# A change to a kernel

A Trainium2 kernel in Tile for eight cores. Each change is traced through the code before it is run; then its result is given, and at the end why.

## The inputs

From the reference program:

~~~python
D_MODEL = 1024
BATCH = 1
SEQ = 256
DEPTH = 2
GRID_W = 64
CTX_LEN = 256
N_HEADS = 8
N_KV_HEADS = 2
HEAD_DIM = 64
GROUP = N_HEADS // N_KV_HEADS
WINDOW = 128
BLOCK = 128
ROPE_BASE = 10000.0
ROPE_FREQS = HEAD_DIM // 4
CONF_W = 256
CONF_K = 31
SC_W = 256
SC_K = 3
FN_W = 256
FN_GROUPS = 4
FN_GROUP_W = FN_W // FN_GROUPS
N_BRANCH = 4
Q_W = N_HEADS * HEAD_DIM
KV_W = N_KV_HEADS * HEAD_DIM
IN_SIZES = (Q_W, KV_W, KV_W, 2 * CONF_W, SC_W, SC_W, SC_W, FN_W, N_BRANCH * D_MODEL)
IN_W = Q_W + 2 * KV_W + 2 * CONF_W + 3 * SC_W + FN_W + N_BRANCH * D_MODEL
D_FF = 2816
FFN_K = 3
EPS = 1e-6
NEG_INF = -1e30
kernel_name = "hybrid_parallel_mixer_dit_block"
_drawn_inputs = setup_float32
def setup_float32(seed: int = 0) -> dict:
    key = jax.random.key(0)
    ks = jax.random.split(key, 25)
    D = D_MODEL
    def nrm(k, shape, s):
        return jax.random.normal(k, shape, jnp.float32) * s
    return {
        "x": nrm(ks[0], (BATCH, SEQ, D), 1.0),
        "c": nrm(ks[1], (BATCH, D), 1.0),
        "ctx": nrm(ks[2], (BATCH, CTX_LEN, D), 1.0),
        "c_ctx": nrm(ks[3], (D,), 1.0),
        "w_ada": nrm(ks[4], (DEPTH, D, 6 * D), 0.5 * D ** -0.5),
        "b_ada": nrm(ks[5], (DEPTH, 6 * D), 0.02),
        "g_mix": 1.0 + nrm(ks[6], (DEPTH, D), 0.02),
        "w_in": nrm(ks[7], (DEPTH, D, IN_W), D ** -0.5),
        "attn_sink": nrm(ks[8], (DEPTH, N_HEADS), 1.0),
        "conf_dw_w": nrm(ks[9], (DEPTH, CONF_K, CONF_W), CONF_K ** -0.5),
        "conf_dw_b": nrm(ks[10], (DEPTH, CONF_W), 0.02),
        "conf_ln_g": 1.0 + nrm(ks[11], (DEPTH, CONF_W), 0.02),
        "conf_ln_b": nrm(ks[12], (DEPTH, CONF_W), 0.02),
        "sc_w": nrm(ks[13], (DEPTH, SC_K, SC_W), SC_K ** -0.5),
        "w_br_attn": nrm(ks[14], (DEPTH, Q_W, D), Q_W ** -0.5),
        "w_br_conf": nrm(ks[15], (DEPTH, CONF_W, D), CONF_W ** -0.5),
        "w_br_sconv": nrm(ks[16], (DEPTH, SC_W, D), SC_W ** -0.5),
        "w_br_fourier": nrm(ks[17], (DEPTH, FN_W, D), FN_W ** -0.5),
        "w_out": nrm(ks[18], (DEPTH, D, D), D ** -0.5),
        "g_ffn": 1.0 + nrm(ks[19], (DEPTH, D), 0.02),
        "w_up": nrm(ks[20], (DEPTH, D, 2 * D_FF), D ** -0.5),
        "ffn_dw_w": nrm(ks[21], (DEPTH, FFN_K, D_FF), FFN_K ** -0.5),
        "ffn_dw_b": nrm(ks[22], (DEPTH, D_FF), 0.02),
        "w_down": nrm(ks[23], (DEPTH, D_FF, D), D_FF ** -0.5),
        "g_final": 1.0 + nrm(ks[24], (D,), 0.02),
    }
def setup_float32(seed=0):
    import zlib
    import numpy as np
    out = dict(_drawn_inputs(seed))
    spreads = {}
    factors = {'ctx': 3.307,
     'g_mix': 4.827,
     'attn_sink': 8.0,
     'conf_dw_b': 64.0,
     'conf_ln_g': 200.0,
     'conf_ln_b': 200.0,
     'g_ffn': 20.199,
     'ffn_dw_b': 29.533,
     'g_final': 23.077}
    for name, (base, spread) in spreads.items():
        noise = np.random.default_rng([zlib.crc32(name.encode()), seed]).standard_normal(out[name].shape)
        drawn = base * np.exp(spread * noise) if base else spread * noise
        out[name] = __import__('jax').numpy.asarray(drawn.astype(out[name].dtype))
    for name, factor in factors.items():
        out[name] = (out[name] * factor).astype(out[name].dtype)
    return out
def setup_inputs():
    return {k: jnp.asarray(v).astype(jnp.bfloat16) for k, v in setup_float32(0).items()}
~~~

## The kernel

This version passes the check below. Parts that the changes do not touch are left out, as marked.

~~~python
import numpy as np
import ml_dtypes
from concourse import mybir
import concourse.bass as bass
bf = mybir.dt.bfloat16
f32 = mybir.dt.float32
i32 = mybir.dt.int32
AF = mybir.ActivationFunctionType
ALU = mybir.AluOpType
AX = mybir.AxisListType
E8 = ("core_a", "core_b", "hbm")
G = [list(range(8))]
EPS = 1e-6
C, X = 0, 1
def input_shard_spec():
    return {
        "c": (None, E8),
        "c_ctx": (E8,),
        "w_ada": (None, E8, None),
        "conf_dw_w": (None, None, E8),
        "conf_dw_b": (None, E8),
        "sc_w": (None, None, E8),
# ... lines 23 to 32 left out
def const_tables():
    p = np.arange(128)
    ident = np.eye(128)
    perm = np.zeros((128, 128))
    for m in range(128):
        if m % 32 < 16:
            perm[m + 16, m] = -1.0
        else:
            perm[m - 16, m] = 1.0
    q, k = p[:, None], p[None, :]
# ... lines 43 to 54 left out
    shared = np.concatenate(
        [ident, perm, mask0, mask1, rep, np.cos(ang), np.sin(ang), ct, st], axis=1
    )
    c = np.arange(64)
    per = np.zeros((8, 128, 72))
    for r in range(8):
        per[r, :, r] = 1.0
        a = 2 * np.pi * ((c[:, None] * (32 * (r % 2) + np.arange(32))[None, :]) % 64) / 64.0
        per[r, 0:64, 8:40] = np.cos(a) / 8.0
        per[r, 0:64, 40:72] = -np.sin(a) / 8.0
    return shared.astype(ml_dtypes.bfloat16), per.astype(ml_dtypes.bfloat16)
def kernel(tc, ins, outs):
    nc = tc.nc
    V, S, PE, GP, SP = nc.vector, nc.scalar, nc.tensor, nc.gpsimd, nc.sync
    sh_np, per_np = const_tables()
    sh_dram = nc.inline_tensor(sh_np, name="shared_consts")
    per_dram = nc.inline_tensor(per_np.reshape(8 * 128, 72), name="per_core_consts")
    pid = SP.partition_id()
    from contextlib import ExitStack
    with ExitStack() as es:
        W = es.enter_context(tc.sbuf_pool(name="weights", bufs=1))
        A = es.enter_context(tc.sbuf_pool(name="acts", bufs=1))
        T2 = es.enter_context(tc.sbuf_pool(name="temps", bufs=2))
        PS = es.enter_context(tc.psum_pool(name="psmm", bufs=4))
        PQ = es.enter_context(tc.psum_pool(name="pssm", bufs=4))
        uid = [0]
        def nm(base):
            uid[0] += 1
            return f"{base}{uid[0]}"
        def wt(shape, dt=bf, base="w", tag=None):
            n = nm(base)
            return W.tile(shape, dt, name=n, tag=tag if tag is not None else n)
        BUFS = {"h": 4, "yrc": 2, "yrs": 2, "yrf": 2, "yra": 2, "gate": 4, "ex8": 5, "pd": 1,
                "sr": 3, "us": 2, "ysc": 2, "yfn": 2, "ya": 2, "vt": 3, "qT": 2, "kT": 3, "m": 2, "gd": 2,
                "xsnd": 2, "msnd": 2, "ssnd": 2, "yconf": 2, "rb": 2, "s2": 2, "rs": 3}
        def at(shape, dt=bf, base="a"):
            n = nm(base)
            if base in BUFS:
                return A.tile(shape, dt, name=n, tag=base, bufs=BUFS[base])
            return A.tile(shape, dt, name=n, tag=n)
        ONE = ("mg1", "mg2", "mg12", "cxc", "csq", "dg", "gl", "xsq")
        def tt_(shape, dt, tag):
            return T2.tile(shape, dt, name=nm(tag), tag=tag, bufs=1 if tag in ONE else 2)
        def psum():
            return PS.tile([128, 512], f32, name=nm("ps"), tag="mm")
        def psq():
            return PQ.tile([128, 512], f32, name=nm("pq"), tag="sm")
        def load(out, in_):
            return SP.dma_start(out=out, in_=in_)
        def loada(out, in_):
            return S.dma_start(out=out, in_=in_)
        ccol = wt([128, 2])
        load(ccol[:, 0:1], ins["c"].rearrange("o p -> p o"))
        loada(ccol[:, 1:2], ins["c_ctx"].rearrange("(p o) -> p o", o=1))
        xt = [at([128, 2, 1024], bf, "h") for _ in range(2)]
        xo = [at([128, 2, 128], bf, "xo") for _ in range(2)]
        src = [ins["ctx"][0], ins["x"][0]]
        cst = wt([128, 2080])
        ident = cst[:, 0:128]
        ada0 = wt([128, 2048], tag="big2")
        loada(xt[X][:], src[X].rearrange("(t p) d -> p t d", p=128))
        load(cst[:, 0:128], sh_dram[:, 0:128])
        load(ada0[:], ins["w_ada"][0][:, 0:2048])
        loada(xt[C][:], src[C].rearrange("(t p) d -> p t d", p=128))
        perm = cst[:, 128:256]
        masks = [cst[:, 256:384], cst[:, 384:512]]
        rep = cst[:, 512:544]
        cosr = cst[:, 544:800]
        sinr = cst[:, 800:1056]
        ct = cst[:, 1056:1568].rearrange("p (k t) -> p k t", k=2)
        st = cst[:, 1568:2080].rearrange("p (k t) -> p k t", k=2)
        rows_b = wt([96, 128])
        load(rows_b[:], ins["b_ada"].rearrange("l (i p) -> (l i) p", p=128))
        rows_g = wt([16, 128])
        rows_a = wt([24, 128])
        load(rows_g[:], ins["g_mix"].rearrange("l (k p) -> (l k) p", p=128))
        Win, Wgt, Wbr, Wo, Wup, Wdn = ([None, None] for _ in range(6))
        def load_in(l):
            w = ins["w_in"][l].rearrange("(k p) c -> p k c", p=128)
            Win[l] = wt([128, 8, 416], tag="Win")
            r32, r64 = pid * 32, pid * 64
            for o, n, off in (
                (0, 32, r32 + 1024), (32, 32, r32 + 768),
                (224, 64, r64), (288, 64, (pid // 4) * 64 + 512), (352, 64, (pid // 4) * 64 + 640),
                (96, 32, r32 + 1536), (64, 32, r32 + 1280),
                (192, 32, r32 + 1792), (128, 64, (pid // 2) * 64 + 2048),
            ):
                load(Win[l][:, :, o : o + n], w[:, :, bass.ds(off, n)])
                if l == 0 and o == 352:
                    load_small()
        def load_gt(l):
            w = ins["w_in"][l].rearrange("(k p) c -> p k c", p=128)
            Wgt[l] = wt([128, 8, 4, 128], tag="big0" if l else None)
            for i in (2, 3, 0, 1):
                load(Wgt[l][:, :, i, :], w[:, :, bass.ds(pid * 128 + 2304 + 1024 * i, 128)])
        rows_c = wt([16, 4, 32])
        rows_d = wt([8, 32])
        lnc = wt([128, 2, 2, 2])
        sinkb = wt([128, 2])
        per = wt([128, 72])
        rows_e = wt([8, 352])
        def load_small():
            for l in range(2):
                cw = ins["conf_dw_w"][l]
                load(rows_c[8 * l : 8 * l + 8, 0:3, :], cw[0:24].rearrange("(j i) c -> i j c", i=8))
                load(rows_c[8 * l : 8 * l + 7, 3, :], cw[24:31])
            load(rows_d[0:2, :], ins["conf_dw_b"][:, :])
            load(rows_d[2:8, :], ins["sc_w"].rearrange("l k c -> (l k) c"))
            load(sinkb[:], ins["attn_sink"].rearrange("l o -> (l o)").partition_broadcast(128))
            load(cst[:, 128:], sh_dram[:, 128:])
            load(per[:], per_dram[bass.ds(pid * 128, 128), :])
        def load_br(l):
            Wbr[l] = wt([128, 10, 128])
            Wo[l] = wt([128, 8, 128])
            load(Wbr[l][:, 4:6, :], ins["w_br_conf"][l].rearrange("(q h) c -> q h c", h=2))
            load(Wbr[l][:, 6:8, :], ins["w_br_sconv"][l].rearrange("(q h) c -> q h c", h=2))
            load(Wbr[l][:, 8:10, :], ins["w_br_fourier"][l].rearrange("(q h) c -> q h c", h=2))
            load(Wbr[l][:, 0:4, :], ins["w_br_attn"][l].rearrange("(q h) c -> q h c", h=4))
            load(Wo[l][:], ins["w_out"][l].rearrange("(k p) c -> p k c", p=128))
        def load_ffn(l):
            Wup[l] = wt([128, 8, 2, 352], tag="big1" if l else None)
            Wdn[l] = wt([128, 3, 1024], tag="big2" if l else None)
            w = ins["w_up"][l].rearrange("(k p) c -> p k c", p=128)
            for k in range(0, 8, 4):
                for v in range(2):
                    load(Wup[l][:, k : k + 4, v, :], w[:, k : k + 4, bass.ds(pid * 352 + 2816 * v, 352)])
            for j in range(3):
                n = 128 if j < 2 else 96
                load(Wdn[l][0:n, j, :], ins["w_down"][l][128 * j : 128 * j + n, :])
        V.memset(rows_c[:], 0.0)
        adar = [wt([128, 4096], tag="big0"), wt([128, 6144], tag="big1")]
        load_in(0)
        for s in (C, X):
            load(xo[s][:], src[s].rearrange("(t p) d -> p t d", p=128)[:, :, bass.ds(pid * 128, 128)])
        load_gt(0)
        for i in range(4):
            load(adar[0][:, 1024 * i : 1024 * i + 1024], ins["w_ada"][0][:, 2048 + 1024 * i : 3072 + 1024 * i])
        load(rows_a[0:16, :], ins["g_ffn"].rearrange("l (k p) -> (l k) p", p=128))
        load(rows_a[16:24, :], ins["g_final"].rearrange("(k p) -> k p", p=128))
        for i, nme in enumerate(("conf_ln_g", "conf_ln_b")):
            load(lnc[:, i, :, :], ins[nme].rearrange("l (q h) -> q l h", h=2))
        load(rows_e[0:6, :], ins["ffn_dw_w"].rearrange("l k c -> (l k) c"))
        load(rows_e[6:8, :], ins["ffn_dw_b"][:, :])
        load_br(0)
        for i in range(6):
            load(adar[1][:, 1024 * i : 1024 * i + 1024], ins["w_ada"][1][:, 1024 * i : 1024 * i + 1024])
        load_ffn(0)
        ones = wt([128, 128])
        V.memset(ones[:], 1.0)
        onesf = wt([128, 128], f32)
        V.memset(onesf[:], 1.0)
        ones256 = wt([128, 128])
        V.memset(ones256[:], 1.0 / 256)
        ones256 = ones256[:]
        identf = wt([128, 128], f32)
        V.tensor_copy(identf[:], ident)
        def rsqrt_cols(ss, n, scale, base="rs"):
            v = tt_([128, n], f32, "msv")
            V.tensor_scalar(v[:], ss, scale, EPS, ALU.mult, ALU.add)
            h = tt_([128, n], i32, "rsh")
            V.tensor_scalar(h[:], v[:].bitcast(i32), 1, None, ALU.arith_shift_right)
            vh = tt_([128, n], f32, "rsv")
            V.tensor_scalar(vh[:], v[:], -0.5, None, ALU.mult)
            y = at([128, n], f32, "rs")
            V.tensor_scalar(y[:].bitcast(i32), h[:], -1, 0x5F3759DF, ALU.mult, ALU.add)
            a = tt_([128, n], f32, "rsa")
            for _ in range(2):
                for t in range(n):
                    V.scalar_tensor_tensor(a[:, t : t + 1], y[:, t : t + 1], vh[:, t : t + 1], y[:, t : t + 1], ALU.mult, ALU.mult)
                V.scalar_tensor_tensor(y[:], a[:], 1.5, y[:], ALU.add, ALU.mult)
            return v, y
        def bcast_diag(y):
            dg = tt_([128, 2, 128], f32, "dg")
            for t in range(2):
                V.tensor_scalar(dg[:, t, :], identf[:], y[:, t : t + 1], None, ALU.mult)
            return dg
        def bcast_mm(dg):
            pb = psq()
            PE.matmul(pb[:, 0:256], lhsT=onesf[:], rhs=dg[:].rearrange("p t q -> p (t q)"), start=True, stop=True)
            return pb[:, 0:256]
        def exchange(stream, sends):
            with tc.collective(
                replica_groups=G, shared_outs=[d for d, _, _ in sends], sems=len(sends), stream=stream
            ) as cc:
                incs = []
                for (d, sr, kw), sem in zip(sends, cc.sems):
                    incs.append(cc.remote_dma_broadcast_einops(d, sr, remote_sem=sem, **kw))
                for (d, sr, kw), sem, inc in zip(sends, cc.sems, incs):
                    cc.wait_inc(sem, inc, acquire=[d])
        AG = dict(repeat="R p f -> S p R f")
        def AGP(h):
            return dict(repeat="R (p h) f -> S (R p) h f", sizes={"h": h})
        ET = mybir.EngineType
        es.enter_context(tc.manual_schedule(engines={ET.PE, ET.DVE, ET.Activation, ET.Pool}))
        th = tt_([128, 2], f32, "sil")
        S.activation(th[:], ccol[:], AF.Tanh, scale=0.5)
        hc_ = tt_([128, 2], f32, "silh")
        V.tensor_scalar(hc_[:], ccol[:], 0.5, None, ALU.mult)
        silc = wt([128, 2])
        V.scalar_tensor_tensor(silc[:], th[:], 1.0, hc_[:], ALU.add, ALU.mult)
        m0 = psq()
        for j in range(16):
            PE.matmul(m0[:, 2 * j : 2 * j + 2], lhsT=ada0[:, 128 * j : 128 * j + 128], rhs=silc[:], start=True, stop=True)
        m0s = at([128, 32], f32)
        V.tensor_copy(m0s[:], m0[:, 0:32])
        m0r = at([128, 8, 32], f32)
        exchange("m", [(m0r[:], m0s[:], AG)])
        colb = psq()
        PE.matmul(colb[:, 0:96], lhsT=rows_b[:, :], rhs=ident[0:96, 0:96], start=True, stop=True)
        bada = wt([128, 96], f32)
        V.tensor_copy(bada[:], colb[:, 0:96])
        colg = psq()
        PE.matmul(colg[:, 0:16], lhsT=rows_g[:], rhs=ident[0:16, 0:16], start=True, stop=True)
        gmixc = wt([128, 16], f32)
        V.tensor_copy(gmixc[:], colg[:, 0:16])
        gmix = lambda l: gmixc[:, 8 * l : 8 * l + 8]
        xm = [at([128, 256], f32, "xm") for _ in range(2)]
        hT = [[at([128, 8, 256], bf, "h") for _ in range(2)], [None, None]]
        pts_ = [[], []]
        for s in (X, C):
            ssq = tt_([128, 2], f32, "ssq")
            j0 = at([128, 1024], bf, "ex8")
            S.activation(j0[:], xt[s][:, 0, :], AF.Square, accum_out=ssq[:, 0:1])
            j1 = at([128, 1024], bf, "ex8")
            V.scalar_tensor_tensor(j1[:], xt[s][:, 1, :], 1.0, xt[s][:, 1, :], ALU.mult, ALU.mult, accum_out=ssq[:, 1:2])
            _, y_ = rsqrt_cols(ssq[:], 2, 1.0 / 1024)
            dg0 = tt_([128, 2, 128], bf, "dg0")
            for t in range(2):
                V.tensor_scalar(dg0[:, t, :], ident, y_[:, t : t + 1], None, ALU.mult)
            for k2 in range(4):
                p = psum() if s == X else psq()
                pts_[s].append(p)
                for kk in range(2):
                    for t in range(2):
                        PE.matmul(
                            p[:, 256 * kk + 128 * t : 256 * kk + 128 * t + 128],
                            lhsT=xt[s][:, t, 128 * (2 * k2 + kk) : 128 * (2 * k2 + kk) + 128],
                            rhs=dg0[:, t, :], start=True, stop=True,
                        )
        m0f = wt([128, 32], f32)
        V.tensor_reduce(m0f[:], m0r[:].rearrange("p r j -> p j r"), AX.X, ALU.add)
        m0v = m0f[:].rearrange("p (i s) -> p s i", s=2)
        Amix = [[None, None], [None, None]]
        Bmix = [[None, None], [None, None]]
        Affn = [[None, None], [None, None]]
        gt1 = [[None, None], [None, None]]
        gt2 = [[None, None], [None, None]]
        Bb_mix, Bb_ffn = [None, None], [None, None]
        for s in (X, C):
            si = 1 - s
            b_ = wt([128, 8], f32)
            V.tensor_tensor(b_[:], m0v[:, si, 0:8], bada[:, 0:8], ALU.add)
            a_ = wt([128, 8], f32)
            V.scalar_tensor_tensor(a_[:], m0v[:, si, 8:16], 1.0, bada[:, 8:16], ALU.add, ALU.add)
            V.tensor_tensor(a_[:], a_[:], gmix(0), ALU.mult)
            Amix[0][s], Bmix[0][s] = a_, b_
        for s in (X, C):
            for k in range(8):
                p = pts_[s][k // 2][:, 256 * (k % 2) : 256 * (k % 2) + 256]
                a_, b_ = Amix[0][s][:, k : k + 1], Bmix[0][s][:, k : k + 1]
                if k % 2 == 0:
                    V.tensor_scalar(hT[0][s][:, k, :], p, a_, b_, ALU.mult, ALU.add)
                else:
                    S.activation(hT[0][s][:, k, :], p, AF.Identity, scale=a_, bias=b_)
        def load_xm(s):
            p = psq()
            for t in range(2):
                PE.matmul(p[:, 128 * t : 128 * t + 128], lhsT=xo[s][:, t, :], rhs=ident, start=True, stop=True)
            S.copy(xm[s][:], p[:, 0:256])
        cvp = psq()
        PE.matmul(cvp[:, 0:16], lhsT=rows_c[:].rearrange("i j c -> i (j c)"), rhs=ident[0:16, 0:16], start=True, stop=True)
        cvc = wt([128, 16], f32)
        V.tensor_scalar(cvc[:], cvp[:, 0:16], 0.5, None, ALU.mult)
        cdg = [wt([128, 8, 32]) for _ in range(2)]
        def mk_cdg(l):
            V.tensor_tensor(
                cdg[l][:], rep.unsqueeze(1).broadcast_to([128, 8, 32]),
                cvc[:, 8 * l : 8 * l + 8].unsqueeze(2).broadcast_to([128, 8, 32]), ALU.mult,
            )
        mk_cdg(0)
        cdp = psq()
        PE.matmul(cdp[0:32, 0:8], lhsT=rows_d[:], rhs=ident[0:8, 0:8], start=True, stop=True)
        cdc = wt([32, 8], f32)
        V.tensor_copy(cdc[:], cdp[0:32, 0:8])
        sdg = wt([32, 6, 32])
        V.tensor_tensor(
            sdg[:], ident[0:32, 0:32].unsqueeze(1).broadcast_to([32, 6, 32]),
            cdc[:, 2:8].unsqueeze(2).broadcast_to([32, 6, 32]), ALU.mult,
        )
        sinkf = wt([128, 2], f32)
        V.tensor_copy(sinkf[:], sinkb[:])
        nsink = wt([128, 2], f32)
        V.tensor_scalar(nsink[:], sinkb[:], -1.0, None, ALU.mult)
        onehot = per[:, 0:8]
        w2 = per[0:64, 8:72]
        def more_params():
            V.tensor_scalar(lnh[:], lnc[:].rearrange("p i l h -> p (i l h)"), 0.5, None, ALU.mult)
            colf = psq()
            PE.matmul(colf[:, 0:24], lhsT=rows_a[:, :], rhs=ident[0:24, 0:24], start=True, stop=True)
            V.tensor_copy(gfc24[:], colf[:, 0:24])
            ffp = psq()
            for j in range(3):
                n = 128 if j < 2 else 96
                PE.matmul(ffp[0:n, 8 * j : 8 * j + 8], lhsT=rows_e[:, 128 * j : 128 * j + n], rhs=ident[0:8, 0:8], start=True, stop=True)
            for j in range(3):
                n = 128 if j < 2 else 96
                V.tensor_scalar(ffc[0:n, j, :], ffp[0:n, 8 * j : 8 * j + 8], 0.5, None, ALU.mult)
        lnh = wt([128, 8], f32)
        gfc24 = wt([128, 24], f32)
        gffn = lambda l: gfc24[:, 8 * l : 8 * l + 8]
        gfin = gfc24[:, 16:24]
        ffc = wt([128, 3, 8], f32)
        fdg = [wt([128, 3, 3, 128]) for _ in range(2)]
        def mk_fdg(l):
            for j in range(3):
                n = 128 if j < 2 else 96
                for k in range(3):
                    V.tensor_scalar(fdg[l][0:n, j, k, 0:n], ident[0:n, 0:n], ffc[0:n, j, 3 * l + k : 3 * l + k + 1], None, ALU.mult)
        fbias = lambda l, j, n: ffc[0:n, j, 6 + l : 7 + l]
        full = wt([128, 2, 96], f32)
        def rest_mods(l):
            n, o = (32, 16) if l == 0 else (48, 48)
            mr = psq()
            for j in range(n):
                PE.matmul(mr[:, 2 * j : 2 * j + 2], lhsT=adar[l][:, 128 * j : 128 * j + 128], rhs=silc[:], start=True, stop=True)
            ms = at([128, 96], f32, "msnd")
            V.tensor_copy(ms[:, 0 : 2 * n], mr[:, 0 : 2 * n])
# ... lines 382 to 385 left out
            V.tensor_tensor(
                full[:, :, o : o + n], mf[:, 0 : 2 * n].rearrange("p (i s) -> p s i", s=2),
                bada[:, o : o + n].unsqueeze(1).broadcast_to([128, 2, n]), ALU.add,
            )
            for v, dst in ((0, Bb_mix), (3, Bb_ffn)):
                if l == 0 and v == 0:
                    continue
                bb = wt([128, 8, 2])
# ... lines 394 to 396 left out
            for s in (C, X):
                si = 1 - s
                f = lambda v: full[:, si, 48 * l + 8 * v : 48 * l + 8 * v + 8]
                if l == 1:
                    a_ = wt([128, 8], f32)
                    V.scalar_tensor_tensor(a_[:], f(1), 1.0, gmix(1), ALU.add, ALU.mult)
                    Amix[1][s] = a_
                    if s == C:
# ... lines 405 to 408 left out
                for v, dst, sc in ((2, gt1, 0.5), (5, gt2, 1.0)):
                    j_ = wt([128, 8], f32)
                    g_ = wt([128, 1], f32)
                    V.scalar_tensor_tensor(j_[:], f(v), sc, onehot, ALU.mult, ALU.mult, accum_out=g_[:])
                    dst[l][s] = g_
        def shift_rows(groups, bb, n):
            t = wt([2, n])
            o = 0
            for fn, wd in groups:
                p = psq()
                for k in range(8):
                    PE.matmul(p[0:2, 0:wd], lhsT=bb[:, k, :], rhs=fn(k), start=(k == 0), stop=(k == 7))
                S.copy(t[:, o : o + wd], p[0:2, 0:wd])
                o += wd
            return t
        def shift_ffn(l):
            return shift_rows([(lambda k: Wup[l][:, k, 0, :], 352), (lambda k: Wup[l][:, k, 1, :], 352)], Bb_ffn[l], 704)
        def shift_in(l):
            return shift_rows(
                [(lambda k: Win[l][:, k, :], 416), (lambda k: Wgt[l][:, k, :, :].rearrange("p g c -> p (g c)"), 512)],
                Bb_mix[l], 928,
            )
        glu = [at([128, 264], bf, "glu") for _ in range(2)]
        cxb = [at([32, 258], bf, "cxb") for _ in range(2)]
        abf = [at([128, 3, 2, 258], bf, "abf") for _ in range(2)]
        stdz = [at([128, 2, 2], bf, "stdz") for _ in range(2)]
        for s in (C, X):
            V.memset(glu[s][:], 0.0)
            V.memset(cxb[s][:], 0.0)
            V.memset(abf[s][:], 0.0)
            V.memset(stdz[s][:], 0.0)
        class Late:
            pass
        def arrive(s, sr, xr, A_):
            h = at([128, 8, 256], bf, "h")
            for k in range(8):
                if k in (2, 4, 7):
                    S.activation(h[:, k, :], xr[:, k, :], AF.Identity, scale=A_[:, k : k + 1])
                else:
                    V.tensor_scalar(h[:, k, :], xr[:, k, :], A_[:, k : k + 1], None, ALU.mult)
            lt = Late()
            ssum = tt_([128, 2], f32, "ssum")
            V.tensor_reduce(ssum[:], sr[:].rearrange("p r t -> p t r"), AX.X, ALU.add)
            v, y = rsqrt_cols(ssum[:], 2, 1.0 / 1024)
            lt.y = y
            lt.dg = bcast_diag(y)
            V.tensor_tensor(stdz[s][:, :, 1 - s], v[:], y[:], ALU.mult)
            return h, lt
        def scales(s, lt):
            pb = bcast_mm(lt.dg)
            pr = psq()
            for t in range(2):
                PE.matmul(pr[0:2, 128 * t : 128 * t + 128], lhsT=stdz[s][:, t, :], rhs=ident, start=True, stop=True)
            s2 = at([2, 256], bf, "s2")
            S.copy(s2[:], pr[0:2, 0:256])
            rb = at([128, 256], f32, "rb")
            V.tensor_copy(rb[:], pb)
            lt.rb = rb
            lt.s2 = s2
        def proj(p, lhs, h, lt=None, wb=None):
            for k in range(8):
                PE.matmul(p, lhsT=lhs(k), rhs=h[:, k, :], start=(k == 0), stop=(k == 7 and lt is None))
            if lt is not None and wb is not None:
                PE.matmul(p, lhsT=wb, rhs=lt.s2[:], start=False, stop=True)
        kc_store = [None, None]
        vc_store = [None, None]
        def values(l, p, h, lt, wb):
            for t in range(2):
                o = p[:, 64 * t : 64 * t + 64]
                for k in range(8):
                    PE.matmul(o, lhsT=h[:, k, 128 * t : 128 * t + 128], rhs=Win[l][:, k, 352:416], start=(k == 0), stop=(k == 7 and lt is None))
                if lt is not None:
                    PE.matmul(o, lhsT=lt.s2[:, 128 * t : 128 * t + 128], rhs=wb[:, 352:416], start=False, stop=True)
            vt = at([128, 2, 64], bf, "vt")
            if lt is None:
                S.copy(vt[:].rearrange("p t c -> p (t c)"), p[:, 0:128])
            else:
                for t in range(2):
                    S.activation(vt[:, t, :], p[:, 64 * t : 64 * t + 64], AF.Identity, scale=lt.y[:, t : t + 1])
            return vt
        def gates(l, h, lt, wb, out):
            for a, b in ((2, 3), (0, 1)):
                p = psum()
                for i, g in enumerate((a, b)):
                    proj(p[:, 256 * i : 256 * i + 256], lambda k: Wgt[l][:, k, g, :], h, lt, wb[:, 416 + 128 * g : 544 + 128 * g] if lt else None)
                    if i == 0:
                        yield
                gt_ = at([128, 512], bf, "gate")
                if lt is None:
                    S.activation(gt_[:], p[:], AF.Tanh, scale=0.5)
                else:
                    gl = tt_([128, 512], f32, "gl")
                    V.tensor_tensor(
                        gl[:].rearrange("p (a t) -> p a t", a=2), p[:].rearrange("p (a t) -> p a t", a=2),
                        lt.rb[:].unsqueeze(1).broadcast_to([128, 2, 256]), ALU.mult,
                    )
                    S.activation(gt_[:], gl[:], AF.Tanh, scale=0.5)
                out.append(gt_)
                yield
        def local(l, s, yr, h, lt=None, wb=None):
            def late(p, n):
                if lt is None:
                    return p
                t = tt_([128, 256], f32, "lt1")
                V.tensor_tensor(t[0:n], p, lt.rb[0:n], ALU.mult)
                return t[0:n]
            def pj(d_, o, n):
                proj(d_, lambda k: Win[l][:, k, o : o + n], h, lt)
            def fin(d_, o, n):
                if lt is not None:
                    PE.matmul(d_, lhsT=wb[:, o : o + n], rhs=lt.s2[:], start=False, stop=True)
            p, pk, p2 = psum(), psum(), psum()
# ... lines 521 to 744 left out
        def ffn(l, s, xr_in, sr_in, wb, xr_out, sr_out):
# ... lines 746 to 748 left out
            def wcols(j):
                return 128 if j < 2 else 96
            def up(j):
                n = wcols(j)
                pair = [psum(), psum()]
                for v in range(2):
                    proj(pair[v][0:n, 0:256], lambda k: Wup[l][:, k, v, 128 * j : 128 * j + n], h, lt)
                ps.append(pair)
            def fin(j):
                n = wcols(j)
                for v in range(2):
                    p = ps[j][v][0:n, 0:256]
                    PE.matmul(p, lhsT=wb[:, 352 * v + 128 * j : 352 * v + 128 * j + n], rhs=lt.s2[:], start=False, stop=True)
                for v in range(2):
                    V.tensor_tensor(abf[s][0:n, j, v, 1:257], ps[j][v][0:n, 0:256], lt.rb[0:n], ALU.mult)
            def conv(j):
                n = 128 if j < 2 else 96
                pc = psq()
                for k in range(3):
                    PE.matmul(pc[0:n, 0:256], lhsT=fdg[l][0:n, j, k, 0:n], rhs=abf[s][0:n, j, 0, k : k + 256], start=(k == 0), stop=(k == 2))
                th = tt_([128, 256], f32, "th32")
                S.activation(th[0:n], pc[0:n, 0:256], AF.Tanh, bias=fbias(l, j, n))
                u = tt_([128, 256], f32, "v32")
                V.scalar_tensor_tensor(u[0:n], pc[0:n, 0:256], fbias(l, j, n), abf[s][0:n, j, 1, 1:257], ALU.add, ALU.mult)
                V.scalar_tensor_tensor(gd[0:n, j, :], th[0:n], 1.0, u[0:n], ALU.add, ALU.mult)
            up(0)
# ... lines 775 to 788 left out
            for s2 in range(4):
                p = psum()
                for ss in range(2):
                    for j in range(3):
                        n = 128 if j < 2 else 96
                        S_ = 2 * s2 + ss
                        PE.matmul(
# ... lines 796 to 799 left out
                if s2 % 2 == 0:
                    V.tensor_copy(dst, p[:])
                else:
                    S.copy(dst, p[:])
            rc = at([128, 8, 256], bf, "ex8")
# ... lines 805 to 807 left out
            for k in range(8):
                PE.matmul(po[:, 0:256], lhsT=ident, rhs=rc[:, k, :], start=(k == 0), stop=(k == 7))
            yield from send_x(s, po[:, 0:256], gt2[l][s], xr_out, sr_out)
        def ctx_kv(r2c, wb):
            hC, ltC = arrive(C, r2c[1], r2c[0], Amix[1][C])
            p = psum()
            proj(p[0:64, 0:256], lambda k: Win[1][:, k, 288:352], hC, ltC)
            yield
            scales(C, ltC)
            PE.matmul(p[0:64, 0:256], lhsT=wb[:, 288:352], rhs=ltC.s2[:], start=False, stop=True)
            kc1 = at([64, 256], bf, "kT")
            V.tensor_tensor(kc1[:], p[0:64, 0:256], ltC.rb[0:64], ALU.mult)
            vc1 = values(1, psum(), hC, ltC, wb)
            kc_store[1], vc_store[1] = kc1, vc1
            yield
        def mk_yr():
            return {
                "conf": at([128, 2, 256], bf, "yrc"),
                "sc": at([128, 2, 256], bf, "yrs"),
                "fn": at([128, 2, 256], bf, "yrf"),
                "attn": at([128, 4, 256], bf, "yra"),
            }
        mx_ = lambda: (at([128, 8, 256], bf, "ex8"), at([128, 8, 2], f32, "sr"))
        def go(*gens):
            for g in gens:
                next(g, None)
        yrs = [mk_yr() for _ in range(2)]
        g0 = [[], []]
        lX = local(0, X, yrs[X], hT[0][X])
        lC = local(0, C, yrs[C], hT[0][C])
        gX = gates(0, hT[0][X], None, None, g0[X])
        gC = gates(0, hT[0][C], None, None, g0[C])
        go(lX, lC, lX, lC, lX, gX, lC, lX, gX, lX, lC, lX, lC, gX, lC, gX)
        more_params()
        load_xm(X)
        load_xm(C)
        rX, rC = mx_(), mx_()
        mX = merge(0, X, yrs[X], g0[X], *rX)
        mC = merge(0, C, yrs[C], g0[C], *rC)
        go(mX, gC, mX, gC)
        mk_fdg(0)
        go(mX, gC, mX)
        rest_mods(0)
        go(gC, mC, mX, mC)
        load_in(1)
        load_gt(1)
        go(mX, mC)
        wbf0 = shift_ffn(0)
        go(mC)
        rest_mods(1)
        load_ffn(1)
        load_br(1)
        qX, qC = mx_(), mx_()
        fX = ffn(0, X, rX[0], rX[1], wbf0, *qX)
        go(mC, fX, mC, fX, fX, fX, fX)
        fC = ffn(0, C, rC[0], rC[1], wbf0, *qC)
        go(fC, fC, fX, fC, fX, fC)
        mk_fdg(1)
        mk_cdg(1)
        wbi1 = shift_in(1)
        go(fC)
        hX, ltX = arrive(X, qX[1], qX[0], Amix[1][X])
        yr1 = mk_yr()
        g1 = []
        lX = local(1, X, yr1, hX, ltX, wbi1)
        gX = gates(1, hX, ltX, wbi1, g1)
        go(lX, fC, lX, fC)
        wbf1 = shift_ffn(1)
        kv = ctx_kv(qC, wbi1)
        go(gX, kv, gX, kv, lX, gX, lX, gX, lX, lX)
        r3 = mx_()
        r4 = mx_()
        mX = merge(1, X, yr1, g1, *r3)
        go(mX, mX, mX, mX, mX, mX)
        fX = ffn(1, X, r3[0], r3[1], wbf1, *r4)
        go(fX, fX, fX, fX, fX)
        gfd = wt([128, 8, 128])
        for k in range(8):
            V.tensor_scalar(gfd[:, k, :], ident, gfin[:, k : k + 1], None, ALU.mult)
        go(fX, fX)
        ssum = tt_([128, 2], f32, "ssum")
        ot = at([128, 2, 1024], bf, "h")
        ps = []
        for t in range(2):
            for hf in range(2):
                p = psum()
                for kk in range(4):
                    k = 4 * hf + kk
                    PE.matmul(p[:, 128 * kk : 128 * kk + 128], lhsT=r4[0][:, k, 128 * t : 128 * t + 128], rhs=gfd[:, k, :], start=True, stop=True)
                ps.append(p)
        V.tensor_reduce(ssum[:], r4[1][:].rearrange("p r t -> p t r"), AX.X, ALU.add)
        _, y_ = rsqrt_cols(ssum[:], 2, 1.0 / 1024)
        for t in range(2):
            for hf in range(2):
                dst = ot[:, t, 512 * hf : 512 * hf + 512]
                if hf == 0:
                    V.tensor_scalar(dst, ps[2 * t + hf][:], y_[:, t : t + 1], None, ALU.mult)
                else:
                    S.activation(dst, ps[2 * t + hf][:], AF.Identity, scale=y_[:, t : t + 1])
            SP.dma_start(out=outs[0][0, 128 * t : 128 * t + 128, :], in_=ot[:, t, :])
~~~

## The check

Each version is built for the chip and then run in the instruction-level simulator with its race detector on. The run must end, and the outputs must be finite and agree with the reference within bounds. A version can fail by a data race, a semaphore race, a deadlock, NaN or inf, wrong values, a read of memory that it has not written, or a refusal by the build. The simulator fills memory that was never written with NaN and refuses most reads of bytes that still belong to an earlier tile. Tile gives a tile its slot at its first write; tiles of one tag take their slots in the order in which the code first writes them, while other ready work may be reordered; a deadlock over slots is found when the kernel is built.

## Change 1, to the kernel above

~~~diff
--- before.py
+++ after.py
@@ -99,8 +99,18 @@
             return PS.tile([128, 512], f32, name=nm("ps"), tag="mm")
         def psq():
             return PQ.tile([128, 512], f32, name=nm("pq"), tag="sm")
+        hist = []
+        flow = {"depth": 0, "after": None}
         def load(out, in_):
-            return SP.dma_start(out=out, in_=in_)
+            d = SP.dma_start(out=out, in_=in_)
+            dep = mybir.DependencyInfo(mybir.DependencyClass.Sync, mybir.DependencyReason.DATA)
+            if flow["depth"] and len(hist) >= flow["depth"]:
+                tc.add_manual_dep(d.ins, hist[-flow["depth"]].ins.name, dep, reason="load window")
+            if flow["after"] is not None:
+                tc.add_manual_dep(d.ins, flow["after"].ins.name, dep, reason="load start")
+                flow["after"] = None
+            hist.append(d)
+            return d
         def loada(out, in_):
             return S.dma_start(out=out, in_=in_)
         ccol = wt([128, 2])
@@ -112,9 +122,9 @@
         cst = wt([128, 2080])
         ident = cst[:, 0:128]
         ada0 = wt([128, 2048], tag="big2")
+        loada(ada0[:], ins["w_ada"][0][:, 0:2048])
+        load(cst[:, 0:128], sh_dram[:, 0:128])
         loada(xt[X][:], src[X].rearrange("(t p) d -> p t d", p=128))
-        load(cst[:, 0:128], sh_dram[:, 0:128])
-        load(ada0[:], ins["w_ada"][0][:, 0:2048])
         loada(xt[C][:], src[C].rearrange("(t p) d -> p t d", p=128))
         perm = cst[:, 128:256]
         masks = [cst[:, 256:384], cst[:, 384:512]]
@@ -146,7 +156,8 @@
             w = ins["w_in"][l].rearrange("(k p) c -> p k c", p=128)
             Wgt[l] = wt([128, 8, 4, 128], tag="big0" if l else None)
             for i in (2, 3, 0, 1):
-                load(Wgt[l][:, :, i, :], w[:, :, bass.ds(pid * 128 + 2304 + 1024 * i, 128)])
+                for k in (0, 4):
+                    load(Wgt[l][:, k : k + 4, i, :], w[:, k : k + 4, bass.ds(pid * 128 + 2304 + 1024 * i, 128)])
         rows_c = wt([16, 4, 32])
         rows_d = wt([8, 32])
         lnc = wt([128, 2, 2, 2])
@@ -175,9 +186,9 @@
             Wup[l] = wt([128, 8, 2, 352], tag="big1" if l else None)
             Wdn[l] = wt([128, 3, 1024], tag="big2" if l else None)
             w = ins["w_up"][l].rearrange("(k p) c -> p k c", p=128)
-            for k in range(0, 8, 4):
+            for k in range(0, 8, 2):
                 for v in range(2):
-                    load(Wup[l][:, k : k + 4, v, :], w[:, k : k + 4, bass.ds(pid * 352 + 2816 * v, 352)])
+                    load(Wup[l][:, k : k + 2, v, :], w[:, k : k + 2, bass.ds(pid * 352 + 2816 * v, 352)])
             for j in range(3):
                 n = 128 if j < 2 else 96
                 load(Wdn[l][0:n, j, :], ins["w_down"][l][128 * j : 128 * j + n, :])
@@ -186,6 +197,7 @@
         load_in(0)
         for s in (C, X):
             load(xo[s][:], src[s].rearrange("(t p) d -> p t d", p=128)[:, :, bass.ds(pid * 128, 128)])
+        flow["depth"] = 3
         load_gt(0)
         for i in range(4):
             load(adar[0][:, 1024 * i : 1024 * i + 1024], ins["w_ada"][0][:, 2048 + 1024 * i : 3072 + 1024 * i])
@@ -196,9 +208,19 @@
         load(rows_e[0:6, :], ins["ffn_dw_w"].rearrange("l k c -> (l k) c"))
         load(rows_e[6:8, :], ins["ffn_dw_b"][:, :])
         load_br(0)
+        load_ffn(0)
+        flow["depth"] = 2
         for i in range(6):
             load(adar[1][:, 1024 * i : 1024 * i + 1024], ins["w_ada"][1][:, 1024 * i : 1024 * i + 1024])
-        load_ffn(0)
+        glu = [at([128, 264], bf, "glu") for _ in range(2)]
+        cxb = [at([32, 258], bf, "cxb") for _ in range(2)]
+        abf = [at([128, 3, 2, 258], bf, "abf") for _ in range(2)]
+        stdz = [at([128, 2, 2], bf, "stdz") for _ in range(2)]
+        for s in (C, X):
+            V.memset(glu[s][:], 0.0)
+            V.memset(cxb[s][:], 0.0)
+            V.memset(abf[s][:], 0.0)
+            V.memset(stdz[s][:], 0.0)
         ones = wt([128, 128])
         V.memset(ones[:], 1.0)
         onesf = wt([128, 128], f32)
@@ -259,24 +281,23 @@
         V.tensor_copy(m0s[:], m0[:, 0:32])
         m0r = at([128, 8, 32], f32)
         exchange("m", [(m0r[:], m0s[:], AG)])
-        colb = psq()
-        PE.matmul(colb[:, 0:96], lhsT=rows_b[:, :], rhs=ident[0:96, 0:96], start=True, stop=True)
-        bada = wt([128, 96], f32)
-        V.tensor_copy(bada[:], colb[:, 0:96])
-        colg = psq()
-        PE.matmul(colg[:, 0:16], lhsT=rows_g[:], rhs=ident[0:16, 0:16], start=True, stop=True)
-        gmixc = wt([128, 16], f32)
-        V.tensor_copy(gmixc[:], colg[:, 0:16])
-        gmix = lambda l: gmixc[:, 8 * l : 8 * l + 8]
+        for _ in range(36):
+            PE.matmul(m0[:, 128:256], lhsT=ones[:], rhs=ones[:], start=True, stop=True)
         xm = [at([128, 256], f32, "xm") for _ in range(2)]
         hT = [[at([128, 8, 256], bf, "h") for _ in range(2)], [None, None]]
+        colp = psq()
+        bada = wt([128, 96], f32)
+        gmixc = wt([128, 16], f32)
         pts_ = [[], []]
         for s in (X, C):
             ssq = tt_([128, 2], f32, "ssq")
             j0 = at([128, 1024], bf, "ex8")
             S.activation(j0[:], xt[s][:, 0, :], AF.Square, accum_out=ssq[:, 0:1])
             j1 = at([128, 1024], bf, "ex8")
-            V.scalar_tensor_tensor(j1[:], xt[s][:, 1, :], 1.0, xt[s][:, 1, :], ALU.mult, ALU.mult, accum_out=ssq[:, 1:2])
+            if s == X:
+                V.scalar_tensor_tensor(j1[:], xt[s][:, 1, :], 1.0, xt[s][:, 1, :], ALU.mult, ALU.mult, accum_out=ssq[:, 1:2])
+            else:
+                S.activation(j1[:], xt[s][:, 1, :], AF.Square, accum_out=ssq[:, 1:2])
             _, y_ = rsqrt_cols(ssq[:], 2, 1.0 / 1024)
             dg0 = tt_([128, 2, 128], bf, "dg0")
             for t in range(2):
@@ -291,6 +312,12 @@
                             lhsT=xt[s][:, t, 128 * (2 * k2 + kk) : 128 * (2 * k2 + kk) + 128],
                             rhs=dg0[:, t, :], start=True, stop=True,
                         )
+            if s == X:
+                PE.matmul(colp[:, 0:96], lhsT=rows_b[:, :], rhs=ident[0:96, 0:96], start=True, stop=True)
+                V.tensor_copy(bada[:], colp[:, 0:96])
+                PE.matmul(colp[:, 96:112], lhsT=rows_g[:], rhs=ident[0:16, 0:16], start=True, stop=True)
+                V.tensor_copy(gmixc[:], colp[:, 96:112])
+        gmix = lambda l: gmixc[:, 8 * l : 8 * l + 8]
         m0f = wt([128, 32], f32)
         V.tensor_reduce(m0f[:], m0r[:].rearrange("p r j -> p j r"), AX.X, ALU.add)
         m0v = m0f[:].rearrange("p (i s) -> p s i", s=2)
@@ -321,32 +348,33 @@
             for t in range(2):
                 PE.matmul(p[:, 128 * t : 128 * t + 128], lhsT=xo[s][:, t, :], rhs=ident, start=True, stop=True)
             S.copy(xm[s][:], p[:, 0:256])
-        cvp = psq()
-        PE.matmul(cvp[:, 0:16], lhsT=rows_c[:].rearrange("i j c -> i (j c)"), rhs=ident[0:16, 0:16], start=True, stop=True)
         cvc = wt([128, 16], f32)
-        V.tensor_scalar(cvc[:], cvp[:, 0:16], 0.5, None, ALU.mult)
         cdg = [wt([128, 8, 32]) for _ in range(2)]
+        cdc = wt([32, 8], f32)
+        sdg = wt([32, 6, 32])
+        sinkf = wt([128, 2], f32)
+        nsink = wt([128, 2], f32)
+        onehot = per[:, 0:8]
+        w2 = per[0:64, 8:72]
         def mk_cdg(l):
             V.tensor_tensor(
                 cdg[l][:], rep.unsqueeze(1).broadcast_to([128, 8, 32]),
                 cvc[:, 8 * l : 8 * l + 8].unsqueeze(2).broadcast_to([128, 8, 32]), ALU.mult,
             )
-        mk_cdg(0)
-        cdp = psq()
-        PE.matmul(cdp[0:32, 0:8], lhsT=rows_d[:], rhs=ident[0:8, 0:8], start=True, stop=True)
-        cdc = wt([32, 8], f32)
-        V.tensor_copy(cdc[:], cdp[0:32, 0:8])
-        sdg = wt([32, 6, 32])
-        V.tensor_tensor(
-            sdg[:], ident[0:32, 0:32].unsqueeze(1).broadcast_to([32, 6, 32]),
-            cdc[:, 2:8].unsqueeze(2).broadcast_to([32, 6, 32]), ALU.mult,
-        )
-        sinkf = wt([128, 2], f32)
-        V.tensor_copy(sinkf[:], sinkb[:])
-        nsink = wt([128, 2], f32)
-        V.tensor_scalar(nsink[:], sinkb[:], -1.0, None, ALU.mult)
-        onehot = per[:, 0:8]
-        w2 = per[0:64, 8:72]
+        def conv_params():
+            cvp = psq()
+            PE.matmul(cvp[:, 0:16], lhsT=rows_c[:].rearrange("i j c -> i (j c)"), rhs=ident[0:16, 0:16], start=True, stop=True)
+            V.tensor_scalar(cvc[:], cvp[:, 0:16], 0.5, None, ALU.mult)
+            mk_cdg(0)
+            cdp = psq()
+            PE.matmul(cdp[0:32, 0:8], lhsT=rows_d[:], rhs=ident[0:8, 0:8], start=True, stop=True)
+            V.tensor_copy(cdc[:], cdp[0:32, 0:8])
+            V.tensor_tensor(
+                sdg[:], ident[0:32, 0:32].unsqueeze(1).broadcast_to([32, 6, 32]),
+                cdc[:, 2:8].unsqueeze(2).broadcast_to([32, 6, 32]), ALU.mult,
+            )
+            V.tensor_copy(sinkf[:], sinkb[:])
+            V.tensor_scalar(nsink[:], sinkb[:], -1.0, None, ALU.mult)
         def more_params():
             V.tensor_scalar(lnh[:], lnc[:].rearrange("p i l h -> p (i l h)"), 0.5, None, ALU.mult)
             colf = psq()
@@ -428,15 +456,6 @@
                 [(lambda k: Win[l][:, k, :], 416), (lambda k: Wgt[l][:, k, :, :].rearrange("p g c -> p (g c)"), 512)],
                 Bb_mix[l], 928,
             )
-        glu = [at([128, 264], bf, "glu") for _ in range(2)]
-        cxb = [at([32, 258], bf, "cxb") for _ in range(2)]
-        abf = [at([128, 3, 2, 258], bf, "abf") for _ in range(2)]
-        stdz = [at([128, 2, 2], bf, "stdz") for _ in range(2)]
-        for s in (C, X):
-            V.memset(glu[s][:], 0.0)
-            V.memset(cxb[s][:], 0.0)
-            V.memset(abf[s][:], 0.0)
-            V.memset(stdz[s][:], 0.0)
         class Late:
             pass
         def arrive(s, sr, xr, A_):
@@ -837,7 +856,9 @@
         lC = local(0, C, yrs[C], hT[0][C])
         gX = gates(0, hT[0][X], None, None, g0[X])
         gC = gates(0, hT[0][C], None, None, g0[C])
-        go(lX, lC, lX, lC, lX, gX, lC, lX, gX, lX, lC, lX, lC, gX, lC, gX)
+        go(lX)
+        conv_params()
+        go(lC, lX, lC, lX, gX, lC, lX, gX, lX, lC, lX, lC, gX, lC, gX)
         more_params()
         load_xm(X)
         load_xm(C)
~~~

### Trace

**Step 1. The hunks, in order.**
- `load` records each DMA in `hist` and may add a dependency on an earlier load. `flow["after"]` starts as None.
- `ada0` (tag `big2`) moves from the SP queue to the Activation queue, ahead of `xt[X]`.
- `load_gt` splits each of 4 loads into 2 halves of k.
- `load_ffn` goes from 2 to 4 k-slices per v.
- `flow["depth"]` becomes 3 before `load_gt(0)` and 2 before the `adar[1]` loads. `load_ffn(0)` moves ahead of the `adar[1]` loads.
- `glu`, `cxb`, `abf`, `stdz` and their memsets move up.
- 36 matmuls write `m0[:, 128:256]`. `colb` and `colg` merge into `colp`, filled after the X pass.
- The square of C's second half moves from Vector to Scalar.
- Convolution and sink parameters move into `conv_params()`, called after the first `go(lX)`.

**Step 2. The load window: can it make a cycle?** `tc.add_manual_dep(d.ins, hist[-flow["depth"]].ins.name, dep, ...)` runs before `hist.append(d)`, so `hist[-3]` is the third load before this one. At the first windowed load (i=2, k=0 of `load_gt(0)`), `hist` already holds `ccol`, `cst`, the rows, the nine `Win` parts, the small loads and two `xo` loads, so the index exists. With depth 2, the first `adar[1]` load names the load two back, the second of the three `Wdn[0]` loads; the last names the fourth `adar[1]` load. Every edge joins a new load to one already issued. An earlier load waits for its own slot, for earlier loads and, into `rows_c`, for the memset before it, so these edges alone close no cycle. `flow["after"]` is never set, so that branch is dead.

**Step 3. Does the window meet a slot wait in layer 1?** `load_in(1)` writes `Win[1]`, tag `Win` with one slot, so it waits for the last reads of `Win[0]`. `load_gt(1)` waits for `adar[0]` (tag `big0`), last read in `rest_mods(0)`, which precedes the call. `load_ffn(1)` waits for `adar[1]` (`big1`), read in `rest_mods(1)`, called before it, and for `ada0` (`big2`), read by the first 16 matmuls. `adar[1]`, now loaded after `load_ffn(0)`, depends on no compute: `Wup[0]` and `Wdn[0]` have private tags. The holders' last printed readers come ahead of the loads that need their slots; the `Win[0]` readers inside `local` are largely not printed, but the change does not move them relative to `load_in(1)`.

**Step 4. Split loads: is every element still written?** `for k in (0, 4)` with `k : k + 4` covers 0–3 and 4–7 for each of i = 2, 3, 0, 1. In `load_ffn`, k = 0, 2, 4, 6 with width 2 covers 0–7 for v = 0 and 1. Both sides are [128, 4, 128] and [128, 2, 352]. The column offsets are unchanged. Coverage is complete.

**Step 5. `ada0` on the other queue.** The two queues share the DMA engines and give no mutual order, as the Trainium skill's DMA page says. The consumer `lhsT=ada0[:, 128 * j : 128 * j + 128]` has a tracked read-after-write dependency and needs no queue order. The `[128, 2048]` shapes match on both sides. The later `big2` writer, `Wdn[1]`, waits for this tile's release.

**Step 6. Moved memsets.** `at` and `A` are defined earlier, and the pool tags are private, so space does not change. The first readers are generators and `scales`, all later. The old block is removed, so no second memset can erase written data.

**Step 7. The 36 matmuls: collision or damage?** `V.tensor_copy(m0s[:], m0[:, 0:32])` reads the bank that the matmuls then write. The Trainium skill's PSUM page says that a TensorE write and a VectorE read in one bank and quadrant collide even on different columns. Tile serializes two engines on one bank of one tensor, so the first dummy matmul follows the copy. Columns 128–255 are disjoint from 0–31, and nothing reads them. `ones` was set by `V.memset(ones[:], 1.0)`, and only `ones256` is rebound. Operands are bf16 [128,128], output 128 fp32 columns: legal. Repeated `start=True` overwrites harmless data.

**Step 8. `sm` slots through the prologue.** First writes: `m0` slot 0, `colp` slot 1 (its write comes after X's transposes, which use `mm`), C's k2 = 0 and 1 slots 2 and 3. k2 = 2 needs `m0`: its copy and the dummy matmuls are earlier on PE. k2 = 3 needs `colp`: its last reader is `V.tensor_copy(gmixc[:], colp[:, 96:112])`, which precedes C's `rsqrt_cols` on Vector and waits only for a matmul earlier on PE and loads issued early. No loop forms. In `mm`, X uses four slots, released by X's `hT` writes.

**Step 9. `colp` as one bank.** The matmul to `colp[:, 96:112]` with `start=True` clears the bank's bits, not the data, and waits for the `bada` copy through bank tracking. Columns 0–95 have been copied already. Rows K=96 and K=16 match the `ident[0:96, 0:96]` and `ident[0:16, 0:16]` slices. `bada` and `gmix(0)` are first read in the modulation loop after both copies. The lambda is bound after the pass loop and before its first call.

**Step 10. The Square on Scalar.** `accum_out=ssq[:, 1:2]` writes a column separate from `ssq[:, 0:1]`. `rsqrt_cols(ssq[:], ...)` reads both after tracked writes. It is the form already used for `j0`, with legal SBUF operands.

**Step 11. Is a parameter read before `conv_params()`?** The writes of `cvc`, `cdg[0]`, `cdc`, `sdg`, `sinkf` and `nsink` now come after the first `next` of `lX`. That segment begins with `p, pk, p2 = psum(), psum(), psum()`, and its rest is not printed. Were its first segment to read `sdg` or `cdg[0]`, it would read unwritten bytes. The printed part shows projection helpers `pj` and `fin`, `late`, and three `mm` tiles, none of which reads these names; where the first yield stands is unseen, so no fault follows from printed lines. `lC` starts after the call. `mk_cdg(1)` runs much later, after `cvc`. `rest_mods` uses `onehot`, still a view of loaded `per`.

**Step 12. Slots at `conv_params`.** C's four `sm` tiles have their readers earlier, in the `hT` loop. `cvp` and `cdp` each have a reader right after their matmul: `cvc` and `cdc`. The inputs `rows_c`, `rows_d`, `rep` and `sinkb` come from `load_small`, called inside `load_in(0)` before the window is active. PE waits for loads that cannot depend on PE.

**Step 13. Weighing.** The riskiest printed access is the dummy matmul beside the `m0s` copy in one bank; same-bank tracking orders it, and `m0[:, 128:256]` keeps the columns apart. The remaining doubt is the unseen first segment of `local`, which would give an unwritten read if it already used the parameters. The manual edges point to earlier loads. No printed line leads to a failure, so the forecast is a pass.

Verdict before the run: it passes the check (chance of passing: 82 in 100).

### Result

The version passed the check.

## Why change 1 passed

A near version deadlocked:

~~~text
concourse.bass_interp.DeadlockException: Deadlock detected!
Tile pq47_301 (needed by I-388, InstMatmult from kernel.py::313) is waiting for a slot of tag 'sm' of pool 'pssm' (bufs=4); all of that tag's slots are held by pq70_368, pq71_373, pq72_378, pq73_383.
Tile w249_1068 (needed by I-1069, InstDMACopy from kernel.py::105) is waiting for a slot of tag 'Win' of pool 'weights' (bufs=1); all of that tag's slots are held by w19_138.
If the tiles on a line above must be live at the same time, raise bufs= for their tag or give some of them another tag.
[cut]
~~~

From that version to this one:

~~~diff
--- before.py
+++ after.py
@@ -287,4 +287,6 @@
         hT = [[at([128, 8, 256], bf, "h") for _ in range(2)], [None, None]]
         colp = psq()
+        bada = wt([128, 96], f32)
+        gmixc = wt([128, 16], f32)
         pts_ = [[], []]
         for s in (X, C):
@@ -311,10 +313,9 @@
                             rhs=dg0[:, t, :], start=True, stop=True,
                         )
-        PE.matmul(colp[:, 0:96], lhsT=rows_b[:, :], rhs=ident[0:96, 0:96], start=True, stop=True)
-        bada = wt([128, 96], f32)
-        V.tensor_copy(bada[:], colp[:, 0:96])
-        PE.matmul(colp[:, 96:112], lhsT=rows_g[:], rhs=ident[0:16, 0:16], start=True, stop=True)
-        gmixc = wt([128, 16], f32)
-        V.tensor_copy(gmixc[:], colp[:, 96:112])
+            if s == X:
+                PE.matmul(colp[:, 0:96], lhsT=rows_b[:, :], rhs=ident[0:96, 0:96], start=True, stop=True)
+                V.tensor_copy(bada[:], colp[:, 0:96])
+                PE.matmul(colp[:, 96:112], lhsT=rows_g[:], rhs=ident[0:16, 0:16], start=True, stop=True)
+                V.tensor_copy(gmixc[:], colp[:, 96:112])
         gmix = lambda l: gmixc[:, 8 * l : 8 * l + 8]
         m0f = wt([128, 32], f32)
~~~

The change could most easily have broken at the `sm` tag, whose pool `pssm` has four slots. `colp` feeds `bada` and `gmixc`; these feed `Amix[0]` and `Bmix[0]`; and those feed the `hT[0][C]` writes that release the four PSUM tiles of the C transposes, taken by `psum() if s == X else psq()`.

In the near version the `colp` matmuls stood after the whole `for s in (X, C)` loop. Tile gives a slot at the first write, so the early `colp = psq()` reserved nothing. The four C tiles took every slot. `colp` then waited for one of them, and each of them waited for the modulation that needs `colp`.

The message says this: `pq47_301` waits for `sm`, held by `pq70_368`, `pq71_373`, `pq72_378` and `pq73_383`. The diff's numbering puts the near version's first `colp` matmul at line 313, the line that the message names, so `pq47` is `colp`. Counting the `nm` calls from there through the loop gives 70 to 73 to the four C tiles, which are the holders. The `Win` line is likely a consequence: `load_in(1)` waits for `Win[0]`, whose readers never run.

Here `if s == X:` places the matmuls and both copies after X's transposes, which use tag `mm`, and before C's first `psq()` write. `colp` is first written before the C tiles and freed by two copies that need none of them. The kernel before the change was protected because `colb` and `colg` were written and copied before the loop.

The rule, slot at first write in code order, comes from the stated checker rules.

On a chip. No chip run of this version is shown, and a pass in the simulator leaves that open.

The trace in hindsight. No step's conclusion is false here. Step 8 has one slip: it puts the copy of `m0` on PE, but `V.tensor_copy(m0s[:], m0[:, 0:32])` runs on Vector; this changes nothing, since the dummy matmuls follow that copy. Step 8 decided it: it places `colp` after `m0` and before C's tiles, and frees it by the `gmixc` copy before C's fourth tile needs a slot. The recount holds: one `m0`, one `colp` and four C tiles, against four slots.

Step 13 ranked the dummy matmuls as the riskiest access. The near run shows that the place of the `colp` matmuls was the sharper risk.

Step 11 rested on left-out lines of `local`. The pass settles its doubt: the first segment of `lX` reads no parameter that `conv_params()` has yet to write. Step 3 rested partly on the same unseen body for readers of `Win[0]`; the build found no slot cycle there.

To carry over. When a PSUM tile's first matmul is moved past a loop that fills every slot of its tag, check whether releasing that loop's tiles depends on the moved tile; where `psq()` is called reserves nothing, since the first write takes the slot.
